# A change to a kernel

A Trainium2 kernel in Tile. Each change is traced through the code before it is run; then its result is given, and at the end why.

## The inputs

From the reference program:

~~~python
D_MODEL = 2048
BATCH = 1
SEQ = 512
DEPTH = 1
MIX_WIDTH = D_MODEL
ATTN_WIDTH = MIX_WIDTH // 2
LRU_WIDTH = MIX_WIDTH - ATTN_WIDTH
HEAD_DIM = 64
N_Q_HEADS = ATTN_WIDTH // HEAD_DIM
N_KV_HEADS = 4
Q_PER_KV = N_Q_HEADS // N_KV_HEADS
WINDOW = 128
BLOCK = 128
ROPE_THETA = 10000.0
LRU_BLOCK = 64
N_LRU_BLOCKS = LRU_WIDTH // LRU_BLOCK
CONV_WIDTH = 4
CONV_PAD_LEFT = 2
CONV_PAD_RIGHT = CONV_WIDTH - 1 - CONV_PAD_LEFT
LRU_C = 8.0
PEER_HEADS = 8
PEER_QDIM = 256
PEER_HALF = PEER_QDIM // 2
N_KEYS = 128
N_EXPERTS = N_KEYS * N_KEYS
PEER_TOPK = 16
PEER_CHUNK = 128
EPS = 1e-6
NEG = -1e30
Q_COLS = N_Q_HEADS * HEAD_DIM
KV_COLS = N_KV_HEADS * HEAD_DIM
IN_COLS = Q_COLS + 2 * KV_COLS + 2 * LRU_WIDTH
kernel_name = "hymba_swa_rglru_peer_encoder"
~~~

The reference program's inputs, by name, type and shape:

~~~text
x: float32 [1, 512, 2048]
g_mix: float32 [1, 2048]
w_in: float32 [1, 2048, 3584]
sink: float32 [1, 16]
conv_w: float32 [1, 4, 1024]
conv_b: float32 [1, 1024]
fwd_wa: float32 [1, 16, 64, 64]
fwd_ba: float32 [1, 1024]
fwd_wx: float32 [1, 16, 64, 64]
fwd_bx: float32 [1, 1024]
fwd_lam: float32 [1, 1024]
bwd_wa: float32 [1, 16, 64, 64]
bwd_ba: float32 [1, 1024]
bwd_wx: float32 [1, 16, 64, 64]
bwd_bx: float32 [1, 1024]
bwd_lam: float32 [1, 1024]
g_attn_out: float32 [1, 1024]
g_lru_out: float32 [1, 1024]
w_out: float32 [1, 2048, 2048]
g_ffn: float32 [1, 2048]
w_pq: float32 [1, 2048, 2048]
sub_k1: float32 [1, 8, 128, 128]
sub_k2: float32 [1, 8, 128, 128]
u_emb: float32 [1, 16384, 2048]
v_emb: float32 [1, 16384, 2048]
g_final: float32 [2048]
~~~

## The kernel

This version passes the check below. Parts that the changes do not touch are left out, as marked.

~~~python
from contextlib import ExitStack
import numpy as np
import concourse.bass as bass
import concourse.tile as tile
from concourse import mybir
from concourse._compat import with_exitstack
F32 = mybir.dt.float32
F32R = mybir.dt.float32r
I32 = mybir.dt.int32
U32 = mybir.dt.uint32
AF = mybir.ActivationFunctionType
ALU = mybir.AluOpType
AX = mybir.AxisListType
PSUM = bass.MemoryType.PSUM
DRAM = bass.MemoryType.DRAM
S = 512
D = 2048
KD = D // 128
NT = S // 128
EPS = 1e-6
NEG = -1e30
# ... lines 22 to 24 left out
NH = 8
TOPK = 16
NSLOT = NH * TOPK
NBLK = 128
GRP = 4
NG = NBLK // GRP
DT = 3
DW = DT * 128
TB = 32
NTB = DW // TB
C_GMIX = 0
# ... lines 36 to 41 left out
C_GB = 112
# ... lines 43 to 67 left out
):
    nc = tc.nc
    V, A, P, T = nc.vector, nc.scalar, nc.gpsimd, nc.tensor
    def pool(name, bufs=1, side="left", **kw):
        es = ExitStack()
        p = es.enter_context(tc.tile_pool(name=name, bufs=bufs, side=side, reuse_waits="tile", **kw))
        ctx.callback(es.close)
        return p, es.close
    ctx.enter_context(tc.manual_schedule())
    const, _ = pool("const")
    rawp, _ = pool("raw", bufs=2)
    hip, _ = pool("hi", bufs=2)
    lop, _ = pool("lo", bufs=2)
    stat, _ = pool("stat", bufs=2)
    psA = ctx.enter_context(tc.tile_pool(name="psA", bufs=4, space=PSUM))
    psB = ctx.enter_context(tc.tile_pool(name="psB", bufs=2, space=PSUM))
    psC = ctx.enter_context(tc.tile_pool(name="psC", bufs=2, space=PSUM))
    dram = ctx.enter_context(tc.tile_pool(name="dram", bufs=1, space=DRAM))
    gd = dram.tile([128, NTB, NBLK, TB], F32, name="gd")
    id_sb = const.tile([128, 128], F32, name="id_sb")
    io_sb = const.tile([128, 128], F32, name="io_sb")
    eps_sb = const.tile([128, 1], F32, name="eps_sb")
    cols_sb = const.tile([128, NCOL], F32, name="cols_sb")
    def col(c):
        return cols_sb[:, c:c + 1]
    srcs = []
    for ct in range(8):
# ... lines 95 to 97 left out
        for kq in range(4):
            srcs.append((w2[c, kq], "p k c -> p (k c)"))
    for half in (1, 0):
        for c in range(4):
            for kq in range(2):
                srcs.append((w_out[c, 2 * half + kq], "p k c -> p (k c)"))
    for c in range(4):
        for kq in range(4):
            srcs.append((w_pq[c, kq], "p k c -> p (k c)"))
    vv = v_emb.rearrange("(g j e) (c n) -> g c e j n", j=GRP, e=128, n=512)
    def usrc(g):
# ... lines 109 to 120 stand in the diff
        raw = rawp.tile([128, D], F32, tag="raw", name="raw")
        if how == "v":
            nc.sync.dma_start(out=raw.rearrange("p (j n) -> p j n", j=GRP), in_=src)
        elif how is None:
# ... lines 125 to 141 stand in the diff
    def mm3(ps, ah, al, bh, bl, first, last):
        T.matmul(ps, ah, bh, start=first, stop=False)
        T.matmul(ps, ah, bl, start=False, stop=False)
        T.matmul(ps, al, bh, start=False, stop=last)
    def rstd_of(ssq, n, w=1):
        r = stat.tile([128, w], F32, tag=f"rstd{w}", name="rstd")
        A.activation(out=r, in_=ssq, func=AF.Sqrt, scale=1.0 / n, bias=eps_sb)
        V.reciprocal(out=r, in_=r)
# ... lines 150 to 168 stand in the diff
    V.memset(xrp, 0.0)
    for g in gwt:
        V.memset(g, 0.0)
    def load_gw(ct):
        t = gwt[ct % 2]
# ... lines 174 to 198 stand in the diff
    lam = cols_sb[:, C_LAM:C_LAM + 16]
    nl = lru2.tile([128, 16], F32, name="nl")
    sg = lru2.tile([128, 16], F32, name="sg")
    t1 = lru2.tile([128, 16], F32, name="t1")
    t2 = lru2.tile([128, 16], F32, name="t2")
    V.tensor_scalar(out=nl, in0=lam, scalar1=-1.0, scalar2=None, op0=ALU.mult)
    V.tensor_tensor(sg, lam, nl, op=ALU.min)
    A.activation(out=sg, in_=sg, func=AF.Sigmoid)
    V.tensor_scalar(out=t1, in0=sg, scalar1=-1.0, scalar2=2.0, op0=ALU.mult, op1=ALU.add)
    V.reciprocal(out=t1, in_=t1)
    V.tensor_tensor(t1, t1, sg, op=ALU.mult)
    V.tensor_tensor(t2, t1, t1, op=ALU.mult)
    V.tensor_scalar(out=sp4, in0=t2, scalar1=1.0 / 17, scalar2=None, op0=ALU.mult)
    for n in (15, 13, 11, 9, 7, 5, 3):
        V.scalar_tensor_tensor(out=sp4, in0=sp4, scalar=1.0 / n, in1=t2, op0=ALU.add, op1=ALU.mult)
    V.scalar_tensor_tensor(out=sp4, in0=sp4, scalar=1.0, in1=t1, op0=ALU.add, op1=ALU.mult)
    V.tensor_scalar(out=nl, in0=nl, scalar1=0.0, scalar2=None, op0=ALU.max)
    V.scalar_tensor_tensor(out=sp4, in0=sp4, scalar=2.0, in1=nl, op0=ALU.mult, op1=ALU.add)
    V.tensor_scalar(out=sp4, in0=sp4, scalar1=4.0, scalar2=None, op0=ALU.mult)
    def proj_cm():
        hi, lo = take()
        ps = psB.tile([128, S], F32, tag="B", name="ps_cm")
        for k in range(KD):
# ... lines 222 to 285 stand in the diff
            else:
# ... lines 287 to 335 stand in the diff
    P.dma_start(out=sink_sb, in_=sink.to_broadcast([128, NQ]))
    def do_rope(src, nh, tt, dst):
        def bc(i):
            return rope_sb[:, i, tt, :].unsqueeze(1).to_broadcast([128, nh, 32])
        s4 = src.rearrange("p (h two d) -> p h two d", two=2, d=32)
        x1, x2 = s4[:, :, 0, :], s4[:, :, 1, :]
        a = rop.tile([128, nh, 32], F32, tag="ra", name="ra")
        b = rop.tile([128, nh, 32], F32, tag="rb", name="rb")
        V.tensor_tensor(a, x1, bc(0), op=ALU.mult)
        P.tensor_tensor(b, x2, bc(1), op=ALU.mult)
        V.tensor_tensor(dst[:, :, 0:32], a, b, op=ALU.subtract)
        a2 = rop.tile([128, nh, 32], F32, tag="ra", name="ra2")
        b2 = rop.tile([128, nh, 32], F32, tag="rb", name="rb2_")
        V.tensor_tensor(a2, x2, bc(0), op=ALU.mult)
        P.tensor_tensor(b2, x1, bc(1), op=ALU.mult)
        V.tensor_tensor(dst[:, :, 32:64], a2, b2, op=ALU.add)
    def transposes(src, n, dst):
        pt = psC.tile([128, 512], F32, tag="C", name="pt")
# ... lines 354 to 357 left out
        s = rop.tile([128, 512], F32, tag="st", name="st_k", bufs=4)
        A.activation(out=s[:, 0:256], in_=ps[:, 0:256], func=AF.Copy, scale=rstd[:, tt:tt + 1])
        A.activation(out=vt[:, tt, :], in_=ps[:, 256:512], func=AF.Copy, scale=rstd[:, tt:tt + 1])
# ... lines 361 to 367 left out
        s = rop.tile([128, 512], F32, tag="st", name="st_q", bufs=4)
        A.activation(out=s, in_=ps, func=AF.Copy, scale=rstd8[:, tt:tt + 1])
# ... lines 370 to 375 left out
    _, ps = next(gen)
    todo = [k_evac(tt, ps[tt]) for tt in range(NT)]
    for c in (0, 1):
        gen = piece(4, xsl(xh), xsl(xl))
        late = []
        for kq, ps in gen:
# ... lines 382 to 388 left out
        todo = [q_evac(c, tt, ps[tt]) for tt in range(NT)]
# ... lines 390 to 393 left out
    x2p, _ = pool("x2")
    yta, yta_close = pool("yta")
    att, att_close = pool("att", bufs=2, side="right")
    att1, att1_close = pool("att1", bufs=1, side="right")
    x2 = x2p.tile([128, NT, D], F32, name="x2")
    yah = yta.tile([128, 8, S], F32R, name="yah")
# ... lines 400 to 425 stand in the diff
        V.tensor_tensor(es, skv, m, op=ALU.subtract)
        V.tensor_scalar(out=m, in0=m, scalar1=-1.0, scalar2=None, op0=ALU.mult)
        A.activation(out=es, in_=es, func=AF.Exp)
        for hh in range(2):
            A.activation(out=s[:, hh, 0:nk], in_=s[:, hh, 0:nk], func=AF.Exp, bias=m[:, hh:hh + 1],
                         accum_out=den[:, hh:hh + 1])
        V.tensor_tensor(den, den, es, op=ALU.add)
        V.reciprocal(out=den, in_=den)
        return n, pr, s, den, k0, nk
    def att_pv(n, pr, s, den, k0, nk):
        nb = nk // 128
        pts = []
        for hh in range(2):
            pt = psC.tile([128, 512], F32, tag="C", name="pt_att")
            for b in range(nb):
                T.transpose(pt[:, b * 128:(b + 1) * 128], s[:, hh, b * 128:(b + 1) * 128], id_sb)
            p = att.tile([128, 384], F32, tag=f"p{hh}", name=f"p{hh}")
            A.copy(p[:, 0:nk], pt[:, 0:nk])
            pts.append(p)
        ps = psB.tile([128, 512], F32, tag="B", name="ps_o")
        kv = pr // 2
        for hh in range(2):
            for b in range(nb):
                T.matmul(ps[:, hh * 64:hh * 64 + 64], pts[hh][:, b * 128:(b + 1) * 128],
                         vt[:, k0 + b, kv * 64:kv * 64 + 64], start=(b == 0), stop=(b == nb - 1))
        if pr == 0:
            y_cur[n] = att1.tile([128, 8, 2, HD], F32, tag="ya", name="y_att")
        V.tensor_tensor(y_cur[n][:, pr], ps[:, 0:128].rearrange("p (a b) -> p a b", a=2),
# ... lines 454 to 464 stand in the diff
                T.transpose(pt[:, j * 128:(j + 1) * 128], y[:, (4 * q + j) * 128:(4 * q + j + 1) * 128], id_sb)
            for j in range(4):
                k = 4 * q + j
                pj = pt[:, j * 128:(j + 1) * 128]
                d = slice(n * 128, (n + 1) * 128)
                A.activation(out=yah[:, k, d], in_=pj, func=AF.Copy, scale=col(C_GA + k))
# ... lines 471 to 493 stand in the diff
        ps = [psA.tile([128, 512], F32, tag="A", name=f"ps_l{tt}") for tt in range(NT)]
        for kq in range(2):
            hi, lo = take()
            for kk in range(4):
                k = 4 * kq + kk
                cc = slice(kk * 512, (kk + 1) * 512)
                for tt in range(NT):
# ... lines 501 to 509 stand in the diff
    ytl_close()
    xnp, _ = pool("xn", side="right")
# ... lines 512 to 542 stand in the diff
                T.transpose(pt[:, j * 128:(j + 1) * 128], xn[:, (4 * q + j) * 128:(4 * q + j + 1) * 128], id_sb)
            if tt == 0:
                hd, ld = H0[:, 4 * q:4 * q + 4, :], L0[:, 4 * q:4 * q + 4, :]
            else:
                d = slice((tt - 1) * 128, tt * 128)
                hd, ld = H1[:, 4 * q:4 * q + 4, d], L1[:, 4 * q:4 * q + 4, d]
# ... lines 549 to 555 stand in the diff
    P.dma_start(out=sk_sb, in_=sk)
    io16 = io_sb[:, 0:16].unsqueeze(1).to_broadcast([128, 32, 16])
    def route_pe(c, tt, q):
        qt = rt1.tile([128, 4, 128], F32, tag="qt", name="qt")
        transposes(q, 4, qt)
        ps = psB.tile([128, 512], F32, tag="B", name="ps_sc")
        for j in range(4):
            T.matmul(ps[:, j * 128:(j + 1) * 128], qt[:, j, :], sk_sb[:, 4 * c + j, :], start=True, stop=True)
        sc = rt2.tile([128, 4, 128], F32, tag="sc", name="sc")
        A.copy(sc.rearrange("p a b -> p (a b)"), ps)
        return sc
    def top16(src, val, ind):
        V.max(out=val[:, 0:8], in_=src)
        V.max_index(out=ind[:, 0:8], in_max=val[:, 0:8], in_values=src)
# ... lines 570 to 576 stand in the diff
        for j in range(4):
            top16(sc[:, j, :], tv[:, j, :], ti[:, j, :])
        V.tensor_copy(tf, ti)
        cand = rt1.tile([128, 2, 256], F32, tag="cand", name="cand")
        v4 = tv.rearrange("p (h s) k -> p h s k", s=2)
        for h in range(2):
            V.tensor_tensor(cand[:, h, :].rearrange("p (a b) -> p a b", a=16),
                            v4[:, h, 0, :].unsqueeze(2).to_broadcast([128, 16, 16]),
                            v4[:, h, 1, :].unsqueeze(1).to_broadcast([128, 16, 16]), op=ALU.add)
        pos = rt2.tile([128, 2, 16], U32, tag="pos", name="pos")
        h0 = 2 * c * 16
        for h in range(2):
            top16(cand[:, h, :], gts[:, tt, h0 + 16 * h:h0 + 16 * h + 16], pos[:, h, :])
        pa = rt2.tile([128, 2, 32], U32, tag="pa", name="pa")
        pf = rt2.tile([128, 2, 32], F32, tag="pf", name="pf")
        pos2 = pos.rearrange("p a b -> p (a b)")
# ... lines 593 to 627 stand in the diff
        V.tensor_reduce(out=sm, in_=g3, op=ALU.max, axis=AX.X)
        V.tensor_tensor(g3, g3, sm.unsqueeze(2).to_broadcast([128, NH, TOPK]), op=ALU.subtract)
        A.activation(out=gts[:, tt, :], in_=gts[:, tt, :], func=AF.Exp)
# ... lines 631 to 637 stand in the diff
    V.scalar_tensor_tensor(out=ef, in0=i1f[:, 0, :], scalar=128.0, in1=i2f[:, 0, :], op0=ALU.mult, op1=ALU.add)
    V.tensor_copy(idx, ef)
    rt2_close()
    rt1_close()
# ... lines 642 to 648 stand in the diff
        pt = psC.tile([128, 512], F32, tag="C", name="pt_l")
        for j, src in enumerate((i1f, i2f, gts)):
            T.transpose(pt[:, j * 128:(j + 1) * 128], src[:, tt, :], id_sb)
        A.copy(lt.rearrange("p a b -> p (a b)"), pt[:, 0:384])
        return lt
    def g_tokens():
        for tt in range(1, NT):
            lt = g_lists(tt)
            for tb in range(128 // TB):
# ... lines 658 to 702 stand in the diff
    def gather_gen():
        a_t, w_t = {}, {}
        def u_step(h, k):
            s = h * TOPK + k
            if k == 0:
                a_t[h] = sml.tile([128, TOPK], F32, tag="act", name="act")
            g = gat.tile([128, D], F32, tag="gat", name="gu")
            P.indirect_dma_start(out=g, out_offset=None, in_=u_emb,
                                 in_offset=bass.IndirectOffsetOnAxis(ap=idx[:, s:s + 1], axis=0))
            V.scalar_tensor_tensor(out=g, in0=g, scalar=1.0, in1=xn0, op0=ALU.mult, op1=ALU.mult,
                                   accum_out=a_t[h][:, k:k + 1])
# ... lines 714 to 720 left out
            g = gat.tile([128, D], F32, tag="gat", name="gv")
# ... lines 722 to 736 left out
    def load_g(g):
        t = wp.tile([128, NTB, GRP, TB], F32, tag="G", name="G", bufs=1)
        nc.sync.dma_start(out=t, in_=gd[:, :, g * GRP:(g + 1) * GRP, :])
        return t
    def weigh(b, G, Wh, Wl):
        j = b % GRP
        ga = acts.pop(b)
        V.tensor_tensor(ga.rearrange("p (a t) -> p a t", t=TB), ga.rearrange("p (a t) -> p a t", t=TB),
                        G[:, :, j, :], op=ALU.mult)
        A.copy(Wh[:, j, :], ga)
        V.tensor_tensor(Wl[:, j, :], ga, Wh[:, j, :].bitcast(F32), op=ALU.subtract)
    def new_w():
        Wh = wp.tile([128, GRP, DW], F32R, tag="Wh", name="Wh")
        Wl = wp.tile([128, GRP, DW], F32R, tag="Wl", name="Wl")
        return Wh, Wl
    def v_unit(c, W):
        Wh, Wl = W
        hi, lo = take()
        ps = []
        for tt in range(DT):
            if tt < 2:
                ps.append(psA.tile([128, 512], F32, tag="A", name="ps_v"))
            else:
                ps.append(psC.tile([128, 512], F32, tag="C", name="ps_v2"))
        for j in range(GRP):
            cc = slice(j * 512, (j + 1) * 512)
            for tt in range(DT):
                d = slice(tt * 128, (tt + 1) * 128)
                mm3(ps[tt], Wh[:, j, d], Wl[:, j, d], hi[:, cc], lo[:, cc], j == 0, j == GRP - 1)
        return ps
    def v_add(c, ps):
        for tt in range(DT):
            d = x2[:, tt + 1, c * 512:(c + 1) * 512]
# ... lines 770 to 811 stand in the diff
    x = np.ascontiguousarray(a["x"][0])
    w_in = a["w_in"][0]
    r = {}
    r["x"] = x
    r["xt"] = x.T.reshape(4, 4, 128, S).transpose(0, 2, 1, 3)
    def cm(v):
        return v.reshape(-1, 128).T
# ... lines 819 to 822 left out
    ], axis=1)
# ... lines 824 to 839 left out
    r["v_emb"] = a["v_emb"][0]
    r["g_ffn"] = a["g_ffn"].reshape(1, D)
    r["g_final"] = a["g_final"].reshape(1, D)
    r["ident"] = np.eye(128, dtype=f)
    r["iota"] = np.broadcast_to(np.arange(128, dtype=f), (128, 128))
    inv = np.power(10000.0, (-np.arange(32, dtype=f) / f(32)).astype(np.float64)).astype(f)
# ... lines 846 to 852 stand in the diff
_OUTS = [((S, D), "float32")]
def kernel(**inputs):
    import concourse.bacc as _bacc
    from concourse.bass_utils import run_bass_kernel_spmd as _run
    nc = _bacc.Bacc("TRN2", target_bir_lowering=False, num_devices=1)
    arrays, args = {}, []
    lay = _layout(inputs)
    for name in _INS:
        a = lay[name]
        arrays[f"in_{name}_dram"] = a
        args.append(nc.dram_tensor(f"in_{name}_dram", a.shape, mybir.dt.from_np(a.dtype), kind="ExternalInput").ap())
    for i, (shape, dtype) in enumerate(_OUTS):
        dt = mybir.dt.from_np(np.dtype(dtype))
        args.append(nc.dram_tensor(f"out_{i}_dram", shape, dt, kind="ExternalOutput").ap())
# ... lines 867 to 870 left out
~~~

## The check

Each version is built for the chip and then run in the instruction-level simulator with its race detector on. The run must end, and the outputs must be finite and agree with the reference within bounds. A version can fail by a data race, a semaphore race, a deadlock, NaN or inf, wrong values, a read of memory that it has not written, or a refusal by the build. The simulator fills memory that was never written with NaN and refuses most reads of bytes that still belong to an earlier tile. Tile gives a tile its slot at its first write; tiles of one tag take their slots in the order in which the code first writes them, while other ready work may be reordered; a deadlock over slots is found when the kernel is built.

## Change 1, to the kernel above

~~~diff
--- before.py
+++ after.py
@@ -109,12 +109,13 @@
         return [(u_t[g * GRP + j], None) for j in range(GRP)]
     def vsrc(g):
         return [(vv[g, c], "v") for c in range(4)]
-    srcs += usrc(0)
+    srcs += usrc(0) + usrc(1)
     for g in range(NG):
-        if g + 1 < NG:
-            srcs += usrc(g + 1)
         srcs += vsrc(g)
-    st = {"next": 0, "split": 0}
+        if g + 2 < NG:
+            srcs += usrc(g + 2)
+    N1 = 16
+    st = {"next": 0, "split": 0, "n3": N1, "xp": None}
     parts = {}
     def split(i):
         src, how = srcs[i]
@@ -125,17 +126,18 @@
             nc.sync.dma_start(out=raw, in_=src)
         else:
             nc.sync.dma_start(out=raw, in_=src.rearrange(how))
-        hi = hip.tile([128, D], F32R, tag="hi", name="hi")
-        lo = lop.tile([128, D], F32R, tag="lo", name="lo")
+        extra = i < st["n3"] and i % 3 == 2
+        hi = (st["xp"] if extra else hip).tile([128, D], F32R, tag="hi", name="hi")
+        lo = (st["xp"] if extra else lop).tile([128, D], F32R, tag="lo", name="lo")
         A.copy(hi, raw)
         V.tensor_tensor(lo, raw, hi.bitcast(F32), op=ALU.subtract)
         parts[i] = (hi, lo)
-    def ahead(n=2):
+    def ahead(n):
         while st["split"] < min(st["next"] + n, len(srcs)):
             split(st["split"])
             st["split"] += 1
     def take():
-        ahead(2)
+        ahead(3 if st["next"] + 2 < st["n3"] else 2)
         i = st["next"]
         st["next"] += 1
         return parts.pop(i)
@@ -150,19 +152,32 @@
         return r
     xgp, xg_close = pool("xg")
     ytl, ytl_close = pool("ytl", side="right")
+    hx, hx_close = pool("hx", side="right")
+    st["xp"] = hx
     lru1, lru1_close = pool("lru1", side="right")
     lru2, lru2_close = pool("lru2", bufs=1, side="right")
     xh = xgp.tile([128, KD, S], F32R, name="xh")
     xl = xgp.tile([128, KD, S], F32R, name="xl")
     ylh = ytl.tile([128, 8, S], F32R, name="ylh")
     yll = ytl.tile([128, 8, S], F32R, name="yll")
-    y_lru = lru1.tile([128, 8, S], F32, name="y_lru")
     rbc = lru1.tile([128, S], F32, name="rbc")
     ones = lru1.tile([128, 128], F32, name="ones")
     sp4 = lru1.tile([128, 16], F32, name="sp4")
     gwt = [lru1.tile([128, 4, 128], F32, name=f"gwt{i}") for i in range(2)]
     xrp = lru1.tile([128, S + 3], F32, name="xrp")
     nc.sync.dma_start(out=cols_sb, in_=cols)
+    ahead(1)
+    for u in range(4):
+        raw = rawp.tile([128, D], F32, tag="raw", name="raw")
+        nc.sync.dma_start(out=raw, in_=xt[u].rearrange("p k t -> p (k t)"))
+        for kk in range(4):
+            k = 4 * u + kk
+            r = raw[:, kk * S:(kk + 1) * S]
+            A.activation(out=xh[:, k, :], in_=r, func=AF.Copy, scale=col(C_GMIX + k))
+            V.scalar_tensor_tensor(out=xl[:, k, :], in0=r, scalar=col(C_GMIX + k),
+                                   in1=xh[:, k, :].bitcast(F32), op0=ALU.mult, op1=ALU.subtract)
+        if u == 2:
+            ahead(2)
     P.dma_start(out=id_sb, in_=ident)
     V.memset(eps_sb, EPS)
     V.memset(ones, 1.0)
@@ -174,25 +189,17 @@
         P.dma_start(out=t[0:64, :, 0:64], in_=gw[ct, 0:64])
         P.dma_start(out=t[64:128, :, 64:128], in_=gw[ct, 64:128])
     load_gw(0)
-    for u in range(4):
-        raw = rawp.tile([128, D], F32, tag="raw", name="raw")
-        nc.sync.dma_start(out=raw, in_=xt[u].rearrange("p k t -> p (k t)"))
-        for kk in range(4):
-            k = 4 * u + kk
-            r = raw[:, kk * S:(kk + 1) * S]
-            A.activation(out=xh[:, k, :], in_=r, func=AF.Copy, scale=col(C_GMIX + k))
-            V.scalar_tensor_tensor(out=xl[:, k, :], in0=r, scalar=col(C_GMIX + k),
-                                   in1=xh[:, k, :].bitcast(F32), op0=ALU.mult, op1=ALU.subtract)
-        if u == 0:
-            ahead(1)
     ssq = stat.tile([128, NT], F32, name="ssq")
     for tt in range(NT):
-        raw = rawp.tile([128, D], F32, tag="raw", name="raw")
-        nc.sync.dma_start(out=raw, in_=x[tt * 128:(tt + 1) * 128, :])
-        A.activation(out=raw, in_=raw, func=AF.Square, accum_out=ssq[:, tt:tt + 1])
+        xs = lru2.tile([128, D], F32, tag="xs", name="xs")
+        nc.sync.dma_start(out=xs, in_=x[tt * 128:(tt + 1) * 128, :])
+        A.activation(out=xs, in_=xs, func=AF.Square, accum_out=ssq[:, tt:tt + 1])
+    ahead(3)
     r4 = rstd_of(ssq, D, NT)
     rstd = const.tile([128, NT], F32, name="rstd")
     rstd8 = const.tile([128, NT], F32, name="rstd8")
+    rstdb = const.tile([128, NT], F32, name="rstdb")
+    rstda = const.tile([128, NT], F32, name="rstda")
     V.tensor_copy(rstd, r4)
     V.tensor_scalar(out=rstd8, in0=r4, scalar1=HD ** -0.5, scalar2=None, op0=ALU.mult)
     P.dma_start(out=io_sb, in_=iota)
@@ -222,64 +229,58 @@
             c = slice(k * 128, (k + 1) * 128)
             mm3(ps, hi[:, c], lo[:, c], xh[:, k, :], xl[:, k, :], k == 0, k == KD - 1)
         return ps
-    ps_y = [None]
-    def y_ssq(ct, ysq):
-        if ct == 0:
-            ps_y[0] = psC.tile([128, S], F32, tag="C", name="ps_y")
-        T.matmul(ps_y[0], ones, ysq, start=(ct == 0), stop=(ct == 7))
-    pend = []
-    for ct in range(8):
-        ps_r = proj_cm()
-        if ct == 0:
-            ps_rb = psC.tile([128, S], F32, tag="C", name="ps_rb")
-            for tt in range(NT):
-                rb = lru2.tile([128, 128], F32, tag="rb", name="rb")
-                V.tensor_scalar(out=rb, in0=ones, scalar1=rstd[:, tt:tt + 1], scalar2=None, op0=ALU.mult)
-                T.matmul(ps_rb[:, tt * 128:(tt + 1) * 128], rb, id_sb, start=True, stop=True)
-            V.tensor_copy(rbc, ps_rb)
-        if ct + 1 < 8:
-            load_gw(ct + 1)
-        V.tensor_tensor(xrp[:, 2:2 + S], ps_r, rbc, op=ALU.mult)
-        cv = lru2.tile([128, S], F32, tag="cv", name="cv")
+    ps_y = psC.tile([128, NT], F32, tag="C", name="ps_y")
+    cvs, gls, gpss, seqs = {}, {}, {}, {}
+    def lru_conv(ct, ps):
+        V.tensor_tensor(xrp[:, 2:2 + S], ps, rbc, op=ALU.mult)
+        cv = lru2.tile([128, S], F32, tag="cv", name="cv", bufs=2)
         V.tensor_scalar(out=cv, in0=xrp[:, 0:S], scalar1=col(C_CW + ct), scalar2=col(C_CB + ct),
                         op0=ALU.mult, op1=ALU.add)
         for j in range(1, 4):
             V.scalar_tensor_tensor(out=cv, in0=xrp[:, j:j + S], scalar=col(C_CW + 8 * j + ct),
                                    in1=cv, op0=ALU.mult, op1=ALU.add)
-        ps_g = proj_cm()
-        gl = lru2.tile([128, S], F32, tag="gl", name="gl")
-        V.tensor_tensor(gl, ps_g, rbc, op=ALU.mult)
+        cvs[ct] = cv
+    def lru_gates(ct):
         gps = []
         for g in range(4):
             p = psA.tile([128, S], F32, tag="A", name=f"ps_gate{g}")
-            T.matmul(p, gwt[ct % 2][:, g, :], cv, start=True, stop=True)
+            T.matmul(p, gwt[ct % 2][:, g, :], cvs[ct], start=True, stop=True)
             gps.append(p)
-        for f in pend:
-            y_ssq(*f)
-        pend = []
-        hs = []
+        gpss[ct] = gps
+        if ct + 2 < 8:
+            load_gw(ct + 2)
+    def lru_act(ct):
+        gps = gpss.pop(ct)
         rt, it, sq = [], [], []
         for d in range(2):
             r = lru2.tile([128, S], F32, tag=f"r{d}", name=f"r{d}")
             i = lru2.tile([128, S], F32, tag=f"i{d}", name=f"i{d}")
             A.activation(out=r, in_=gps[2 * d], func=AF.Sigmoid, bias=col(C_BA + 8 * d + ct))
             A.activation(out=i, in_=gps[2 * d + 1], func=AF.Sigmoid, bias=col(C_BX + 8 * d + ct))
-            A.activation(out=r, in_=r, func=AF.Tanh, scale=sp4[:, 8 * d + ct:8 * d + ct + 1])
             rt.append(r)
             it.append(i)
+        for d in range(2):
+            r = rt[d]
+            A.activation(out=r, in_=r, func=AF.Tanh, scale=sp4[:, 8 * d + ct:8 * d + ct + 1])
         for d in range(2):
             s = lru2.tile([128, S], F32, tag=f"s{d}", name=f"s{d}")
             A.activation(out=s, in_=rt[d], func=AF.Sqrt)
             sq.append(s)
-        A.activation(out=gl, in_=gl, func=AF.Gelu_apprx_tanh)
+        A.activation(out=gls[ct], in_=gls[ct], func=AF.Gelu_apprx_tanh)
+        seqs[ct] = (rt, it, sq)
+    def lru_scan(ct):
+        rt, it, sq = seqs.pop(ct)
+        cv, gl = cvs.pop(ct), gls.pop(ct)
+        hs = []
+        for d in range(2):
+            P.tensor_tensor(it[d], it[d], cv, op=ALU.mult)
         for d in range(2):
             r, i, s = rt[d], it[d], sq[d]
-            P.tensor_tensor(i, i, cv, op=ALU.mult)
             V.tensor_scalar(out=r, in0=r, scalar1=1.0, scalar2=None, op0=ALU.add)
             V.reciprocal(out=r, in_=r)
             V.scalar_tensor_tensor(out=s, in0=s, scalar=2.0, in1=r, op0=ALU.mult, op1=ALU.mult)
+            V.tensor_scalar(out=r, in0=r, scalar1=2.0, scalar2=-1.0, op0=ALU.mult, op1=ALU.add)
             V.tensor_tensor(s, s, i, op=ALU.mult)
-            V.tensor_scalar(out=r, in0=r, scalar1=2.0, scalar2=-1.0, op0=ALU.mult, op1=ALU.add)
             h = lru2.tile([128, S], F32, tag=f"h{d}", name=f"h{d}")
             if d == 0:
                 V.tensor_tensor_scan(out=h, data0=r, data1=s, initial=0.0, op0=ALU.mult, op1=ALU.add)
@@ -287,49 +288,82 @@
                 V.tensor_tensor_scan(out=h[:, ::-1], data0=r[:, ::-1], data1=s[:, ::-1], initial=0.0,
                                      op0=ALU.mult, op1=ALU.add)
             hs.append(h)
-        y = y_lru[:, ct, :]
-        V.tensor_tensor(y, hs[0], hs[1], op=ALU.add)
+        y = hs[0]
+        V.tensor_tensor(y, y, hs[1], op=ALU.add)
         V.tensor_tensor(y, y, gl, op=ALU.mult)
         ysq = lru2.tile([128, S], F32, tag="ysq", name="ysq")
         P.tensor_tensor(ysq, y, y, op=ALU.mult)
-        pend.append((ct, ysq))
-    def piece(c_units, lh, ll):
+        A.activation(out=ylh[:, ct, :], in_=y, func=AF.Copy, scale=col(C_GB + ct))
+        V.scalar_tensor_tensor(out=yll[:, ct, :], in0=y, scalar=col(C_GB + ct),
+                               in1=ylh[:, ct, :].bitcast(F32), op0=ALU.mult, op1=ALU.subtract)
+        return ysq
+    def y_ssq(ct, ysq):
+        for tt in range(NT):
+            T.matmul(ps_y[:, tt:tt + 1], ysq[:, tt * 128:(tt + 1) * 128], ones[:, 0:1],
+                     start=(ct == 0 and tt == 0), stop=(ct == 7 and tt == NT - 1))
+    pend = []
+    for ct in range(8):
+        ps_r = proj_cm()
+        if ct == 0:
+            load_gw(1)
+            ps_rb = psC.tile([128, S], F32, tag="C", name="ps_rb")
+            for tt in range(NT):
+                rb = lru2.tile([128, 128], F32, tag="rb", name="rb")
+                V.tensor_scalar(out=rb, in0=ones, scalar1=rstd[:, tt:tt + 1], scalar2=None, op0=ALU.mult)
+                T.matmul(ps_rb[:, tt * 128:(tt + 1) * 128], rb, id_sb, start=True, stop=True)
+            V.tensor_copy(rbc, ps_rb)
+        else:
+            lru_gates(ct - 1)
+            lru_act(ct - 1)
+        lru_conv(ct, ps_r)
+        ps_g = proj_cm()
+        for f in pend:
+            y_ssq(*f)
+        pend = []
+        gl = lru2.tile([128, S], F32, tag="gl", name="gl", bufs=2)
+        V.tensor_tensor(gl, ps_g, rbc, op=ALU.mult)
+        gls[ct] = gl
+        if ct > 0:
+            pend.append((ct - 1, lru_scan(ct - 1)))
+    def piece(c_units, lh, ll, outer=None):
         ps = [psA.tile([128, 512], F32, tag="A", name=f"ps_p{tt}") for tt in range(NT)]
         nk = 4 * c_units
         for kq in range(c_units):
             hi, lo = take()
-            for kk in range(4):
+            todo = [(kk, tt) for kk in range(4) for tt in range(NT)]
+            if kq == 0 and outer:
+                todo = [(kk, tt) for tt in outer for kk in range(4)]
+            for kk, tt in todo:
                 k = 4 * kq + kk
                 c = slice(kk * 512, (kk + 1) * 512)
-                for tt in range(NT):
-                    mm3(ps[tt], lh(k, tt), ll(k, tt), hi[:, c], lo[:, c], k == 0, k == nk - 1)
+                mm3(ps[tt], lh(k, tt), ll(k, tt), hi[:, c], lo[:, c], k == 0, k == nk - 1)
             yield kq, ps
     def xsl(t):
         return lambda k, tt: t[:, k, tt * 128:(tt + 1) * 128]
     gen = piece(4, xsl(xh), xsl(xl))
+    lru_gates(7)
+    lru_act(7)
     next(gen)
     for f in pend:
         y_ssq(*f)
-    rb2 = lru1.tile([128, S], F32, name="rb2")
-    A.activation(out=rb2, in_=ps_y[0], func=AF.Sqrt, scale=1.0 / 1024, bias=eps_sb)
-    V.reciprocal(out=rb2, in_=rb2)
-    for ct in range(8):
-        y = y_lru[:, ct, :]
-        V.scalar_tensor_tensor(out=y, in0=y, scalar=col(C_GB + ct), in1=rb2, op0=ALU.mult, op1=ALU.mult)
-        A.copy(ylh[:, ct, :], y)
-        V.tensor_tensor(yll[:, ct, :], y, ylh[:, ct, :].bitcast(F32), op=ALU.subtract)
-        if ct == 3:
-            next(gen)
+    ysq7 = lru_scan(7)
     next(gen)
+    y_ssq(7, ysq7)
+    next(gen)
+    ssqb = stat.tile([128, NT], F32, name="ssqb")
+    V.tensor_copy(ssqb, ps_y)
+    rb4 = rstd_of(ssqb, 1024, NT)
+    V.tensor_copy(rstdb, rb4)
     lru2_close()
     lru1_close()
+    hx_close()
     qkp, qk_close = pool("qk", side="right")
     rop, rop_close = pool("rop", bufs=2, side="right")
     qT = qkp.tile([128, 8, S], F32, name="qT")
     kT = qkp.tile([128, NKV, S], F32, name="kT")
     vt = qkp.tile([128, NT, NKV * HD], F32, name="vt")
     rope_sb = qkp.tile([128, 2, NT, 32], F32, name="rope_sb")
-    mask_sb = qkp.tile([128, 2, 128], F32, name="mask_sb")
+    mask_sb = qkp.tile([128, 384], F32, name="mask_sb")
     sink_sb = qkp.tile([128, NQ], F32, name="sink_sb")
     P.dma_start(out=rope_sb, in_=rope)
     P.dma_start(out=mask_sb, in_=mask)
@@ -400,26 +434,21 @@
     yal = yta.tile([128, 8, S], F32R, name="yal")
     P.dma_start(out=x2, in_=x.rearrange("(t p) d -> p t d", p=128))
     y_cur = {}
+    ssqa = stat.tile([128, NT], F32, name="ssqa")
     def att_scores(n, pr):
         k0, k1 = max(n - 1, 0), min(n + 1, NT - 1)
         nk = (k1 - k0 + 1) * 128
-        s = att.tile([128, 2, 384], F32, tag="s", name="s_att", bufs=3)
+        s = att.tile([128, 2, 384], F32, tag="s", name="s_att", bufs=4)
         for hh in range(2):
             ps = psB.tile([128, 512], F32, tag="B", name="ps_s")
             pl = slice(hh * 64, hh * 64 + 64)
             T.matmul(ps[:, 0:nk], qT[pl, pr, n * 128:(n + 1) * 128],
                      kT[pl, pr // 2, k0 * 128:k0 * 128 + nk], start=True, stop=True)
-            o = 0
-            for kb in range(k0, k1 + 1):
-                if kb == n:
-                    V.tensor_copy(s[:, hh, o:o + 128], ps[:, o:o + 128])
-                else:
-                    V.tensor_tensor(s[:, hh, o:o + 128], ps[:, o:o + 128], mask_sb[:, 0 if kb < n else 1, :],
-                                    op=ALU.add)
-                o += 128
-        m = att.tile([128, 2], F32, tag="m", name="m_att")
-        den = att.tile([128, 2], F32, tag="den", name="den")
-        es = att.tile([128, 2], F32, tag="es", name="es")
+            mo = (k0 - n + 1) * 128
+            V.tensor_tensor(s[:, hh, 0:nk], ps[:, 0:nk], mask_sb[:, mo:mo + nk], op=ALU.add)
+        m = att.tile([128, 2], F32, tag="m", name="m_att", bufs=4)
+        den = att.tile([128, 2], F32, tag="den", name="den", bufs=4)
+        es = att.tile([128, 2], F32, tag="es", name="es", bufs=4)
         skv = sink_sb[:, 2 * pr:2 * pr + 2]
         V.tensor_reduce(out=m, in_=s[:, :, 0:nk], op=ALU.max, axis=AX.X)
         V.tensor_tensor(m, m, skv, op=ALU.max)
@@ -454,11 +483,8 @@
                         den.unsqueeze(2).to_broadcast([128, 2, HD]), op=ALU.mult)
     def att_out(n):
         y = y_cur.pop(n).rearrange("p a b c -> p (a b c)")
-        sq = att1.tile([128, 1], F32, tag="sq", name="sq")
         jk = att1.tile([128, 1024], F32, tag="jk", name="jk")
-        A.activation(out=jk, in_=y, func=AF.Square, accum_out=sq)
-        r = rstd_of(sq, 1024)
-        V.tensor_scalar(out=y, in0=y, scalar1=r, scalar2=None, op0=ALU.mult)
+        A.activation(out=jk, in_=y, func=AF.Square, accum_out=ssqa[:, n:n + 1])
         for q in range(2):
             pt = psC.tile([128, 512], F32, tag="C", name="pt_y")
             for j in range(4):
@@ -471,23 +497,24 @@
                 V.scalar_tensor_tensor(out=yal[:, k, d], in0=pj, scalar=col(C_GA + k),
                                        in1=yah[:, k, d].bitcast(F32), op0=ALU.mult, op1=ALU.subtract)
     def att_gen():
-        prev = None
+        prev = []
         for n in range(NT):
             for pr in range(8):
-                cur = att_scores(n, pr)
+                prev.append(att_scores(n, pr))
                 yield
-                if prev is not None:
-                    att_pv(*prev)
-                    if prev[1] == 7:
-                        att_out(prev[0])
-                prev = cur
-        yield
-        att_pv(*prev)
-        att_out(prev[0])
-    def add_piece(c, ps):
+                if len(prev) > 2:
+                    f = prev.pop(0)
+                    att_pv(*f)
+                    if f[1] == 7:
+                        att_out(f[0])
+        for f in prev:
+            yield
+            att_pv(*f)
+        att_out(NT - 1)
+    def add_piece(c, ps, r):
         for tt in range(NT):
             d = x2[:, tt, c * 512:(c + 1) * 512]
-            V.tensor_tensor(d, ps[tt], d, op=ALU.add)
+            V.scalar_tensor_tensor(out=d, in0=ps[tt], scalar=r[:, tt:tt + 1], in1=d, op0=ALU.mult, op1=ALU.add)
     ag = att_gen()
     next(ag)
     for c in range(4):
@@ -501,9 +528,11 @@
                     d = slice(tt * 128, (tt + 1) * 128)
                     mm3(ps[tt], ylh[:, k, d], yll[:, k, d], hi[:, cc], lo[:, cc], k == 0, k == 7)
                 next(ag, None)
-        add_piece(c, ps)
+        add_piece(c, ps, rstdb)
     for _ in ag:
         pass
+    ra4 = rstd_of(ssqa, 1024, NT)
+    V.tensor_copy(rstda, ra4)
     att1_close()
     att_close()
     qk_close()
@@ -512,31 +541,26 @@
     H1 = xnp.tile([128, KD, DW], F32R, name="H1")
     L1 = xnp.tile([128, KD, DW], F32R, name="L1")
     xn0 = xnp.tile([128, D], F32, name="xn0")
-    for c in range(4):
-        for kq, ps in piece(2, xsl(yah), xsl(yal)):
-            pass
-        add_piece(c, ps)
-    yta_close()
-    lst, _ = pool("lst")
-    h0p, h0_close = pool("h0")
-    tmp, tmp_close = pool("tmp")
-    idx = lst.tile([128, NSLOT], I32, name="idx")
-    gate0 = lst.tile([128, NSLOT], F32, name="gate0")
-    i1f = lst.tile([128, NT, NSLOT], F32, name="i1f")
-    i2f = lst.tile([128, NT, NSLOT], F32, name="i2f")
-    gts = lst.tile([128, NT, NSLOT], F32, name="gts")
-    H0 = h0p.tile([128, KD, 128], F32R, name="H0")
-    L0 = h0p.tile([128, KD, 128], F32R, name="L0")
-    gbc = tmp.tile([128, D], F32, name="gbc")
+    uap, _ = pool("ua", bufs=GRP, side="right")
+    gbp, gb_close = pool("gb", side="right")
+    gbc = gbp.tile([128, D], F32, name="gbc")
     P.dma_start(out=gbc, in_=g_ffn.to_broadcast([128, D]))
-    def xh_of(t0, t1):
-        return lambda k, tt: t0[:, k, :] if tt == 0 else t1[:, k, (tt - 1) * 128:tt * 128]
-    for tt in range(NT):
-        xn = xn0 if tt == 0 else tmp.tile([128, D], F32, tag="xn", name="xn")
+    sq4 = gbp.tile([128, NT, 4], F32, name="sq4")
+    jk4 = gbp.tile([128, 512], F32, name="jk4")
+    def sq_piece(c, tt):
+        A.activation(out=jk4, in_=x2[:, tt, c * 512:(c + 1) * 512], func=AF.Square, accum_out=sq4[:, tt, c:c + 1])
+    def add_tile(c, tt, p, r):
+        d = x2[:, tt, c * 512:(c + 1) * 512]
+        V.scalar_tensor_tensor(out=d, in0=p, scalar=r[:, tt:tt + 1], in1=d, op0=ALU.mult, op1=ALU.add)
+        sq_piece(c, tt)
+    def norm_tile(tt):
+        xn = xn0 if tt == 0 else gbp.tile([128, D], F32, tag="xn", name="xn")
         sq = stat.tile([128, 1], F32, tag="sqx", name="sqx")
-        A.activation(out=xn, in_=x2[:, tt, :], func=AF.Square, accum_out=sq)
+        V.tensor_reduce(out=sq, in_=sq4[:, tt, :], op=ALU.add, axis=AX.X)
         r = rstd_of(sq, D)
         V.scalar_tensor_tensor(out=xn, in0=x2[:, tt, :], scalar=r, in1=gbc, op0=ALU.mult, op1=ALU.mult)
+        return xn
+    def xnt_tile(tt, xn):
         for q in range(4):
             pt = psC.tile([128, 512], F32, tag="C", name="pt_x")
             for j in range(4):
@@ -549,7 +573,41 @@
             p3 = pt.rearrange("p (j t) -> p j t", j=4)
             A.copy(hd, p3)
             V.tensor_tensor(ld, p3, hd.bitcast(F32), op=ALU.subtract)
-    tmp_close()
+    for c in range(3):
+        for kq, ps in piece(2, xsl(yah), xsl(yal)):
+            pass
+        for tt in range(NT):
+            add_tile(c, tt, ps[tt], rstda)
+    un = [take(), take()]
+    order = (1, 2, 3, 0)
+    done = []
+    for tt in order:
+        p = psA.tile([128, 512], F32, tag="A", name=f"ps_z{tt}")
+        d = slice(tt * 128, (tt + 1) * 128)
+        for k in range(8):
+            hi, lo = un[k // 4]
+            cc = slice((k % 4) * 512, (k % 4 + 1) * 512)
+            mm3(p, yah[:, k, d], yal[:, k, d], hi[:, cc], lo[:, cc], k == 0, k == 7)
+        add_tile(3, tt, p, rstda)
+        done.append((tt, norm_tile(tt)))
+        if len(done) > 1:
+            xnt_tile(*done.pop(0))
+    yta_close()
+    lst, _ = pool("lst")
+    ga1p, _ = pool("ga1", bufs=GRP)
+    lst2, lst2_close = pool("lst2")
+    h0p, h0_close = pool("h0")
+    idx = lst.tile([128, NSLOT], I32, name="idx")
+    gate0 = lst.tile([128, NSLOT], F32, name="gate0")
+    i1f = lst2.tile([128, NT, NSLOT], F32, name="i1f")
+    i2f = lst2.tile([128, NT, NSLOT], F32, name="i2f")
+    gts = lst2.tile([128, NT, NSLOT], F32, name="gts")
+    H0 = h0p.tile([128, KD, 128], F32R, name="H0")
+    L0 = h0p.tile([128, KD, 128], F32R, name="L0")
+    xnt_tile(*done.pop(0))
+    gb_close()
+    def xh_of(t0, t1):
+        return lambda k, tt: t0[:, k, :] if tt == 0 else t1[:, k, (tt - 1) * 128:tt * 128]
     rt1, rt1_close = pool("rt1")
     rt2, rt2_close = pool("rt2", bufs=2)
     sk_sb = rt1.tile([128, 16, 128], F32, name="sk_sb")
@@ -570,7 +628,13 @@
         V.match_replace(out=src, in_to_replace=val[:, 0:8], in_values=src, imm_value=-3.0e38)
         V.max(out=val[:, 8:16], in_=src)
         V.max_index(out=ind[:, 8:16], in_max=val[:, 8:16], in_values=src)
+    late_red = []
+    def flush_red():
+        for d, eq in late_red:
+            V.tensor_reduce(out=d, in_=eq, op=ALU.add, axis=AX.X)
+        late_red.clear()
     def route_dve(c, tt, sc):
+        eqs = []
         tv = rt2.tile([128, 4, 16], F32, tag="tv", name="tv")
         ti = rt2.tile([128, 4, 16], U32, tag="ti", name="ti")
         tf = rt2.tile([128, 4, 16], F32, tag="tf", name="tf")
@@ -593,35 +657,34 @@
         V.tensor_scalar(out=pa[:, 0, :], in0=pos2, scalar1=4, scalar2=None, op0=ALU.logical_shift_right)
         V.tensor_scalar(out=pa[:, 1, :], in0=pos2, scalar1=15, scalar2=None, op0=ALU.bitwise_and)
         V.tensor_copy(pf, pa)
+        flush_red()
         for s, dst in ((0, i1f), (1, i2f)):
-            eq = rt1.tile([128, 32, 16], F32, tag="eq", name="eq")
-            V.tensor_tensor(eq, pf[:, s, :].unsqueeze(2).to_broadcast([128, 32, 16]), io16, op=ALU.is_equal)
+            eq = rt1.tile([128, 32, 16], F32, tag=f"eq{s}", name="eq")
+            P.tensor_tensor(eq, pf[:, s, :].unsqueeze(2).to_broadcast([128, 32, 16]), io16, op=ALU.subtract)
+            V.tensor_scalar(out=eq, in0=eq, scalar1=0.0, scalar2=None, op0=ALU.is_equal)
             for h in range(2):
-                V.tensor_tensor(eq[:, 16 * h:16 * h + 16, :], eq[:, 16 * h:16 * h + 16, :],
+                P.tensor_tensor(eq[:, 16 * h:16 * h + 16, :], eq[:, 16 * h:16 * h + 16, :],
                                 tf[:, 2 * h + s, :].unsqueeze(1).to_broadcast([128, 16, 16]), op=ALU.mult)
-            V.tensor_reduce(out=dst[:, tt, h0:h0 + 32], in_=eq, op=ALU.add, axis=AX.X)
+            eqs.append((dst[:, tt, h0:h0 + 32], eq))
+        return eqs
     queue = []
     def route_step():
         if queue:
-            c, tt, q = queue.pop(0)
-            sc = route_pe(c, tt, q)
-            route_dve(c, tt, sc)
+            f = queue.pop(0)
+            sc = route_pe(*f)
+            late_red.extend(route_dve(f[0], f[1], sc))
     for c in range(4):
-        for kq, ps in piece(4, xh_of(H0, H1), xh_of(L0, L1)):
+        for kq, ps in piece(4, xh_of(H0, H1), xh_of(L0, L1), order if c == 0 else None):
             if kq < 3:
                 route_step()
-        last = queue.pop(0) if queue else None
         qs = []
         for tt in range(NT):
-            if tt == 3 and last is not None:
-                sc = route_pe(*last)
-                route_dve(last[0], last[1], sc)
+            if tt == 3:
+                route_step()
             q = rt1.tile([128, 512], F32, tag=f"q{tt}", name=f"q{tt}")
             A.copy(q, ps[tt])
             qs.append((c, tt, q))
         queue += qs
-    while queue:
-        route_step()
     def softmax_gates(tt):
         g3 = gts[:, tt, :].rearrange("p (h k) -> p h k", h=NH)
         sm = stat.tile([128, NH], F32, tag="sm", name="sm")
@@ -631,7 +694,25 @@
         V.tensor_reduce(out=sm, in_=g3, op=ALU.add, axis=AX.X)
         V.reciprocal(out=sm, in_=sm)
         V.tensor_tensor(g3, g3, sm.unsqueeze(2).to_broadcast([128, NH, TOPK]), op=ALU.mult)
-    for tt in range(NT):
+    def u_block(b):
+        hi, lo = take()
+        ps = psB.tile([128, 512], F32, tag="B", name="ps_u")
+        for k in range(KD):
+            c = slice(k * 128, (k + 1) * 128)
+            mm3(ps[:, 0:DW], hi[:, c], lo[:, c], H1[:, k, :], L1[:, k, :], k == 0, k == KD - 1)
+        return ps
+    acts = {}
+    def gelu_block(b, ps):
+        p = ga1p if b // GRP == 1 else uap
+        ga = p.tile([128, DW], F32, tag="ga", name="ga")
+        A.activation(out=ga, in_=ps[:, 0:DW], func=AF.Gelu_apprx_tanh)
+        acts[b] = ga
+    for j in range(GRP):
+        ps = u_block(j)
+        route_step()
+        gelu_block(j, ps)
+    flush_red()
+    for tt in (1, 2, 3, 0):
         softmax_gates(tt)
     V.tensor_copy(gate0, gts[:, 0, :])
     ef = rt1.tile([128, NSLOT], F32, name="ef")
@@ -642,7 +723,6 @@
     h0_close()
     gsp, gs_close = pool("gst", bufs=1)
     oh, oh_close = pool("oh", bufs=2)
-    uap, _ = pool("ua", bufs=1, side="right")
     NB = 8
     def g_lists(tt):
         lt = oh.tile([128, 3, 128], F32, tag="lt", name="lt")
@@ -658,45 +738,34 @@
                 stg = gsp.tile([128, NBLK, TB], F32, tag="stg", name="stg")
                 for t0 in range(0, TB, NB):
                     ta = tb * TB + t0
-                    B = oh.tile([128, NB, 128], F32, tag="B", name="ohB")
+                    B = oh.tile([128, NB, 128], F32, tag="B", name="ohB", bufs=3)
                     P.tensor_tensor(B, io_sb.unsqueeze(1).to_broadcast([128, NB, 128]),
                                     lt[:, 1, ta:ta + NB].unsqueeze(2).to_broadcast([128, NB, 128]),
                                     op=ALU.subtract)
                     V.tensor_scalar(out=B, in0=B, scalar1=0.0, scalar2=None, op0=ALU.is_equal)
                     for tq in range(0, NB, 4):
                         ps = psC.tile([128, 4, 128], F32, tag="C", name="ps_G")
+                        Ao = oh.tile([128, 4, 128], F32, tag="A", name="ohA", bufs=3)
                         for t in range(4):
                             tk = ta + tq + t
-                            Ao = oh.tile([128, 128], F32, tag="A", name="ohA", bufs=4)
-                            V.tensor_scalar(out=Ao, in0=io_sb, scalar1=lt[:, 0, tk:tk + 1],
+                            V.tensor_scalar(out=Ao[:, t, :], in0=io_sb, scalar1=lt[:, 0, tk:tk + 1],
                                             scalar2=lt[:, 2, tk:tk + 1], op0=ALU.is_equal, op1=ALU.mult)
-                            T.matmul(ps[:, t, :], B[:, tq + t, :], Ao, start=True, stop=True)
+                            T.matmul(ps[:, t, :], B[:, tq + t, :], Ao[:, t, :], start=True, stop=True)
                         A.copy(stg[:, :, t0 + tq:t0 + tq + 4], ps.rearrange("p t i -> p i t"))
                     yield
                 nc.sync.dma_start(out=gd[:, (tt - 1) * (128 // TB) + tb], in_=stg)
-    acts = {}
-    def u_block(b):
-        hi, lo = take()
-        ps = psB.tile([128, 512], F32, tag="B", name="ps_u")
-        for k in range(KD):
-            c = slice(k * 128, (k + 1) * 128)
-            mm3(ps[:, 0:DW], hi[:, c], lo[:, c], H1[:, k, :], L1[:, k, :], k == 0, k == KD - 1)
-        return ps
-    def gelu_block(b, ps):
-        ga = uap.tile([128, DW], F32, tag="ga", name="ga", bufs=GRP)
-        A.activation(out=ga, in_=ps[:, 0:DW], func=AF.Gelu_apprx_tanh)
-        acts[b] = ga
     gt_gen = g_tokens()
     nstep = DW // NB
     for j in range(GRP):
         for _ in range(nstep // GRP):
             next(gt_gen, None)
-        ps = u_block(j)
-        gelu_block(j, ps)
+        ps = u_block(GRP + j)
+        gelu_block(GRP + j, ps)
     for _ in gt_gen:
         pass
     oh_close()
     gs_close()
+    lst2_close()
     wp, w_close = pool("w", bufs=2)
     gat, gat_close = pool("gat", bufs=3, side="right")
     sml, sml_close = pool("sml", bufs=2)
@@ -770,42 +839,42 @@
             V.tensor_tensor(d, ps[tt], d, op=ALU.add)
     def tick():
         next(gg, None)
-    G = load_g(0)
-    Wc = new_w()
-    for j in range(GRP):
-        weigh(j, G, *Wc)
+    Ws = {}
+    def weigh_group(g):
+        G = load_g(g)
+        Ws[g] = new_w()
+        for j in range(GRP):
+            weigh(g * GRP + j, G, *Ws[g])
+    weigh_group(0)
+    weigh_group(1)
     for g in range(NG):
-        Wn = None
-        if g + 1 < NG:
-            G = load_g(g + 1)
-            Wn = new_w()
+        W = Ws.pop(g)
+        n2 = g + 2 < NG
+        for c in range(4):
+            ps = v_unit(c, W)
+            v_add(c, ps)
+            tick()
+            if c == 1 and n2:
+                G = load_g(g + 2)
+        if n2:
+            Ws[g + 2] = new_w()
             for j in range(GRP):
-                b = (g + 1) * GRP + j
+                b = (g + 2) * GRP + j
                 ps = u_block(b)
                 gelu_block(b, ps)
-                weigh(b, G, *Wn)
+                weigh(b, G, *Ws[g + 2])
                 tick()
-        for c in range(4):
-            ps = v_unit(c, Wc)
-            v_add(c, ps)
-            tick()
-        Wc = Wn
     for _ in gg:
         pass
-    sml_close()
-    gat_close()
-    w_close()
-    fin, fin_close = pool("fin", bufs=2)
-    gf = fin.tile([128, D], F32, tag="gf", name="gf", bufs=1)
+    gf = rawp.tile([128, D], F32, tag="raw", name="gf")
     P.dma_start(out=gf, in_=g_final.to_broadcast([128, D]))
-    for tt in (1, 2, 3, 0):
-        o = fin.tile([128, D], F32, tag="o", name="o")
+    for tt in (0, 1, 2, 3):
+        o = gat.tile([128, D], F32, tag="gat", name="o")
         sq = stat.tile([128, 1], F32, tag="sqx", name="sqf")
         A.activation(out=o, in_=x2[:, tt, :], func=AF.Square, accum_out=sq)
         r = rstd_of(sq, D)
         V.scalar_tensor_tensor(out=o, in0=x2[:, tt, :], scalar=r, in1=gf, op0=ALU.mult, op1=ALU.mult)
         nc.sync.dma_start(out=out[tt * 128:(tt + 1) * 128, :], in_=o)
-    fin_close()
 def _layout(inp):
     f = np.float32
     a = {k: np.asarray(v) for k, v in inp.items()}
@@ -846,7 +915,8 @@
     ang = np.arange(S, dtype=f)[:, None] * inv[None, :]
     r["rope"] = np.stack([np.cos(ang), np.sin(ang)]).astype(f).reshape(2, NT, 128, 32).transpose(2, 0, 1, 3)
     i, j = np.arange(128)[:, None], np.arange(128)[None, :]
-    r["mask"] = np.stack([np.where(j >= i, 0.0, NEG), np.where(j <= i, 0.0, NEG)], axis=1).astype(f)
+    r["mask"] = np.concatenate([np.where(j >= i, 0.0, NEG), np.zeros((128, 128)), np.where(j <= i, 0.0, NEG)],
+                               axis=1).astype(f)
     return {k: np.ascontiguousarray(v) for k, v in r.items()}
 _INS = ["x", "xt", "cols", "w1", "w2", "gw", "sink", "w_out", "w_pq", "sk", "u_t", "u_emb", "v_emb",
         "g_ffn", "g_final", "ident", "iota", "rope", "mask"]
~~~

### Trace

1. Hunks in order.
- srcs: u groups 0 and 1 lead, then v0, u2, v1, and so on. A third hi/lo pair goes to pool "hx" for units 2, 5, 8, 11, 14.
- LRU: pipelined by one ct. `y_lru` and `rb2` go. `xs` is new, `cv` and `gl` get 2 bufs, and `ps_y` is [128,4].
- Attention: mask [128,384], three heads in flight, norms deferred to `rstdb`/`rstda`.
- Pools "ua" and "gb" open on the right. The last w_out piece runs per token tile in order (1,2,3,0), with `norm_tile`/`xnt_tile`.
- Routing: equality on GpSimd, tags eq0/eq1, `late_red`.
- u blocks 0-3 run under routing and 4-7 under G. Pools "ga1" and "lst2" are new.
- The main loop runs two groups ahead. The tail reuses "raw" and "gat".

2. Does the third split pair ever need a slot whose reader comes later? `ahead(3 if st["next"] + 2 < st["n3"] else 2)`. take(0) splits 0 and 1 (hip/lop) and 2 (hx). take(1) splits 3 onto unit 0's slot, whose matmuls are already written. take(6) splits 8 onto hx, last read as unit 5. take(13) splits 15 onto 12's slot. take(14) splits nothing new, and take(15) splits 16 onto 13's. Each reuse follows its last reader. hx closes after unit 14, in stack order lru2, lru1, hx.

3. Space in the LRU phase, in bytes.
- Right: ytl 32768; hx 16384; lru1 2048+512+64+4096+2060 = 8780; lru2 256+512+8192 (xs)+4096 (cv)+4096 (gl)+16384 (r,i,s,h)+2048 (ysq) = 35584. Sum 93516.
- Left: raw, hi and lo 49152; xg 65536; const about 1.6 K (cols taken as 120 wide, as C_GB=112 plus 8 suggests; NCOL itself is unseen); stat about 0.45 K. Sum about 116.8 K.
- The total is near 210300, against about 208 KiB. It fits by under 3 KiB.

4. LRU order. ct=0: proj, rbc, conv(0), gl(0). ct=1: gates(0), act(0), conv(1), then scan(0). cv(0) and cv(1) live together in 2 bufs, and cv(2) takes cv(0)'s slot after scan(0). r, i and s of act(1) come at ct=2, after scan(0). `ysq`(0) is read by `y_ssq` at ct=2 before scan(1) writes the next one. gwt: gates(0) reads gwt[0], then load_gw(2) overwrites it, a tracked WAR. `lru_act(7)` frees the four psA slots before `next(gen)` writes ps_p.

5. `ps_y` accumulation: `start=(ct == 0 and tt == 0)`. Does one start suffice for four columns? The Trainium skill's PSUM page says first_mm clears the bits of the whole bank over the quadrants written. Columns 1-3 therefore find clear bits and overwrite, and later ct add. Token tt lands on partitions of column tt, which is the layout `r[:, tt:tt + 1]` needs.

6. Mask: n=0 gives mo=128, nk=256 (zeros, next). n=1 gives mo=0, nk=384. n=3 gives mo=0, nk=256 (previous, zeros). This agrees with the host concatenation. Attention holds three heads in 4 bufs, and `for f in prev` drains the last two and then calls `att_out(3)`. Row scaling commutes with the product over features, so the deferred norms are equal in value.

7. Last w_out piece. Pool: `gbp, gb_close = pool("gb", side="right")`, with the default `bufs=1`. `xn = xn0 if tt == 0 else gbp.tile([128, D], F32, tag="xn", name="xn")` passes no bufs. By hand:
- tt=1: `done.append((tt, norm_tile(tt)))` writes xn(1) by `V.scalar_tensor_tensor(out=xn, ...)`. len(done)=1, so there is no transpose.
- tt=2: `norm_tile(2)` runs first and writes xn(2), tag xn. Only afterwards does `xnt_tile(*done.pop(0))` write the transposes that read xn(1).
So with one slot, xn(2)'s first write needs the release of xn(1), and all readers of xn(1) stand later in the code.

8. Can those readers run past the waiting write? The 16 transposes of xn(1) on TensorE need only xn(1) and psC slots. psC has two bufs: q=0 and q=1 fill them, and q=2 needs q=0's `pt` released. That release needs `V.tensor_tensor(ld, p3, ...)`, which sits on the Vector queue behind the write of xn(2). That write waits for the q=3 transposes. The cycle is: V's xn(2) write, PE's transposes q=2 and 3, V's ld for q=0, V's xn(2) write. The Trainium skill's PSUM page calls VectorE's queue strict FIFO, so nothing overtakes at run time.

9. Would the builder reorder V's ld ahead of xn(2)? The context enters `tc.manual_schedule()`, which names written order as the schedule. The code's own care supports that reading: route_step stands at `tt == 3` before q3 is rewritten, and `flush_red()` stands before eq is rewritten. Only free reordering of ready work would dissolve the cycle. In the old loop each xn was transposed in the same trip that wrote it, so one slot was enough there.

10. Remaining places.
- H0/L0 reuse yta's space after its last matmuls are written.
- Route: q0..q2 pop at kq 0..2, and q3 pops before it is rewritten. The last four pop beside u_block 0..3.
- acts: blocks 0-3 in ua, 4-7 in ga1, later groups in ua after weigh has popped them.
- W: two bufs. W(2) is written after v_unit(0..3) of group 0, and G(2) loads after weigh(1).
- Source order u0 u1 v0 u2 v1 matches consumption.
- `eq` on GpSimd touches SBUF only.

11. Weighing. The LRU space sum is tight but fits. Values look right throughout. The one fault followed to its end is tag "xn" with one slot, rewritten for tile 2 before the code reads tile 1, closed into a cycle through psC and the Vector queue. Under written order it is certain and is met when the kernel is built. The forecast is a deadlock. The doubt left is whether the scheduler may move the transposes and their evacuations earlier.

Verdict before the run: it deadlocks (chance of passing: 9 in 100).

### Result

The version deadlocked.

~~~text
DeadlockException: Deadlock detected!
Tile hi_4674 (needed by I-4676, InstTensorCopy from kernel.py::132) is waiting for a slot of tag 'hi' (without tag= or offset=, a tile's tag is its name) of pool 'hi' (bufs=2); all of that tag's slots are held by hi_4606, hi_4668.
Tile raw_5012 (needed by I-5013, InstDMACopy from kernel.py::128) is waiting for a slot of tag 'raw' (without tag= or offset=, a tile's tag is its name) of pool 'raw' (bufs=2); all of that tag's slots are held by raw_4672, raw_4958.
If the tiles on a line above must be live at the same time, raise bufs= for their tag or give some of them another tag.
  line 937, in kernel: with tile.TileContext(nc) as tc:
~~~

## Trying a fix

`hi_4674`, needed by I-4676, waits for `hi` slots held by `hi_4606` and `hi_4668`. By consumption, 16 + 12 + 8 + 6 units precede `un = [take(), take()]`, so these are units 44, 42 and 43. The first `take()` splits 43; the second calls `ahead(2)` and splits 44, while every matmul on 42 is written below. The blocked `A.copy` holds back `sq_piece`, hence xn(1) and its transposes, which precede the matmuls for tiles 3 and 0. `raw_5012` waits behind `raw_4672` (unit 44) and `raw_4958` (45). The change's `un` line caused it. The second take must split nothing; `take(1)` does that without a third pair. Steps 7 to 9 hold for the same slip on tag `xn`, hidden so far: `xnt_tile` must precede `norm_tile`.

~~~diff
--- before.py
+++ after.py
@@ -137,6 +137,6 @@
             split(st["split"])
             st["split"] += 1
-    def take():
-        ahead(3 if st["next"] + 2 < st["n3"] else 2)
+    def take(n=2):
+        ahead(3 if st["next"] + 2 < st["n3"] else n)
         i = st["next"]
         st["next"] += 1
@@ -579,5 +579,5 @@
         for tt in range(NT):
             add_tile(c, tt, ps[tt], rstda)
-    un = [take(), take()]
+    un = [take(), take(1)]
     order = (1, 2, 3, 0)
     done = []
@@ -590,7 +590,7 @@
             mm3(p, yah[:, k, d], yal[:, k, d], hi[:, cc], lo[:, cc], k == 0, k == 7)
         add_tile(3, tt, p, rstda)
+        if done:
+            xnt_tile(*done.pop(0))
         done.append((tt, norm_tile(tt)))
-        if len(done) > 1:
-            xnt_tile(*done.pop(0))
     yta_close()
     lst, _ = pool("lst")
~~~

Unit 44 is now split by routing's first `take()`, after all readers of units 42 and 43. Each xn is transposed before its slot is rewritten, and tile 0 still remains for the H0 step. No buffer is added. The routing phase sums to about 209 KB of about 212,800 bytes, and the main loop to about 210 KB, so space is tight. The left-out gather lines and anything later than this deadlock remain unproven, but the printed orders close. Chance of passing: 80 in 100.

The patched version passed the check.

The pass confirms that the three hunks together cure the fault for the check; no hunk ran alone, so the `xn` reorder is not proven necessary, and the patched version was not run on a chip. Given up are the prefetch of unit 44 beside the `order` loop and the writing of `norm_tile(tt)` ahead of the previous tile's transposes. The printed lines show no further place to mend.

## Why change 1 failed

The rule comes from the code and the message: in written order, a slot request must not stand on an engine's queue ahead of work that the last readers of all its tag's holders depend on. Before the change `piece` wrote all matmuls of one unit before the next `take()`, so the same `ahead(2)` was safe; each xn was likewise transposed in the trip that wrote it.

On a chip. The build stops while the instructions are being ordered, so no program exists and nothing reaches a chip.

The trace in hindsight. Right outcome, wrong cause. Steps 7 to 9 decided it on tag "xn", which the message does not name. `norm_tile(1)` needs a Sqrt queued behind the blocked copy, so that cycle was not yet reached. It is likely a second deadlock, but was not run alone; the patched version lacks it, since `xnt_tile` now precedes `norm_tile`.

Step 2, "take(0) splits 0 and 1 (hip/lop) and 2 (hx)", is false: `ahead(1)`, `ahead(2)` and `ahead(3)` had already split them, so take(0) splits nothing. Its slot check ended at unit 16 and missed `un`.

Step 11 says of the `xn` cycle that it "is met when the kernel is built". That is false: the build stops at the `hi` cycle first. Step 9 left the builder's ordering as a doubt; the reported cycle fits written order. The patched version's pass settles the space doubt of step 3. Two loose statements did not matter: steps 1 and 6 say three heads, but each `att_scores` call holds two heads, so three pairs are held; and step 1 puts the routing equality on GpSimd, where only the subtract and the multiply run, while `is_equal` stays on Vector.

To carry over. When a loop is rewritten to hold several prefetched units at once, count the slots that the last prefetch inside the take call requests, and trace whether the holders' last readers depend on work queued behind that prefetch's copy.
